# A change to a kernel

A Trainium2 kernel in raw Bass. Each change is traced through the code before it is run; then its result is given, and at the end why.

## The inputs

From the reference program:

~~~python
D_MODEL = 2048
BATCH = 1
SEQ = 256
DEPTH = 2
GRID_W = 64
CTX_LEN = 256
HEAD_DIM = 128
N_Q_HEADS = 8
N_KV_HEADS = 2
Q_PER_KV = N_Q_HEADS // N_KV_HEADS
ATTN_W = N_Q_HEADS * HEAD_DIM
KV_W = N_KV_HEADS * HEAD_DIM
Q_BLOCK = 128
ATTN_SCALE = HEAD_DIM ** -0.5
ROPE_THETA = 10000.0
AXIS_DIM = HEAD_DIM // 2
N_FREQ = AXIS_DIM // 2
CONV_CH = 1024
CONV_WIDTH = 31
CHUNK = 128
SGU_W = D_MODEL
SGU_GROUPS = 8
SGU_GW = SGU_W // SGU_GROUPS
EV_SPLITS = [KV_W, 2 * KV_W, 2 * KV_W + ATTN_W, 2 * KV_W + 2 * ATTN_W,
             2 * KV_W + 2 * ATTN_W + 2 * CONV_CH]
EV_IN = 2 * KV_W + 2 * ATTN_W + 3 * CONV_CH
EV_MIX = ATTN_W + CONV_CH
OD_IN = 3 * SGU_W
N_EVEN = (DEPTH + 1) // 2
N_ODD = DEPTH // 2
EPS = 1e-6
_first_inputs = first_inputs
_narrow_inputs = first_inputs
DEPTH_2 = 1
ATTN_HEADS = 8
ATTN_HEAD_DIM = 128
ATTN_WIDTH = ATTN_HEADS * ATTN_HEAD_DIM
SSM_WIDTH = D_MODEL // 4
SSM_GROUP = 16
SSM_GROUPS = SSM_WIDTH // SSM_GROUP
SSM_STATE = 64
DT_MIN = 1e-3
def setup_inputs(seed=0):
    out = dict(first_inputs(seed))
    for name, value in second_inputs(seed + 1).items():
        if name != "x":
            out[name + "_2"] = value
    return out
def setup_inputs(seed=0):
    import zlib
    import numpy as np
    out = dict(_drawn_inputs(seed))
    spreads = {}
    factors = {'b_ada_2': 8.0,
     'norm1_w_2': 8.0,
     'b_forget_2': 8.0,
     'q_norm_w_2': 8.0,
     'k_norm_w_2': 8.0,
     'ssm_A_re_2': 64.0,
     'ssm_A_im_2': 64.0,
     'ssm_log_dt_2': 64.0,
     'ssm_B_re_2': 64.0,
     'ssm_B_im_2': 64.0,
     'ssm_C_re_2': 64.0,
     'ssm_C_im_2': 64.0,
     'ssm_D_2': 8.0,
     'w_glu_2': 8.0,
     'b_glu_2': 8.0,
     'w_ssm_up_2': 3.148,
     'norm2_w_2': 8.0,
     'w_peer_q_2': 4.836,
     'peer_sub_keys_2': 4.858,
     'peer_u_2': 5.439,
     'peer_v_2': 4.847}
    for name, (base, spread) in spreads.items():
        noise = np.random.default_rng([zlib.crc32(name.encode()), seed]).standard_normal(out[name].shape)
        drawn = base * np.exp(spread * noise) if base else spread * noise
        out[name] = __import__('jax').numpy.asarray(drawn.astype(out[name].dtype))
    for name, factor in factors.items():
        out[name] = (out[name] * factor).astype(out[name].dtype)
    return out
~~~

## The kernel

This version passes the check below. Parts that the changes do not touch are left out, as marked.

~~~python
from contextlib import ExitStack
import concourse.bass as bass
from concourse import mybir
from concourse.alu_op_type import AluOpType as ALU
import numpy as np
F32 = mybir.dt.float32
U32 = mybir.dt.uint32
ACT = mybir.ActivationFunctionType
AX = mybir.AxisListType.X
P = 128
TOK = 256
D = 2048
DT = D // P
EPS = 1e-6
CHUNK = 2048
SLOTS = 4
HEADS = 8
HD = 128
KV = 2
CONV_T = 8
CONV_W = 31
PADW = TOK + CONV_W - 1
SEL = 16
NSLOT = HEADS * SEL
# ... lines 25 to 32 stand in the diff
LATE_FROM = 104
FREED = 32
V_ON_PE = [4 + 5 * i for i in range(8)]
EARLY_DENSE = {8: 0, 12: 1, 16: 2, 20: 3, 24: 4, 28: 5, 25: 6, 29: 7}
PAIRS = P // 2
BSLOTS = 3
FIRST_OUT = NSLOT + 48
DENSE_OUT = 2 * NSLOT - 8
HALF = D // 2
NEG = -1e30
LOWEST = -3.0e38
_hi = float(np.float32(np.floor(2 * np.pi * 2.0 ** 8) / 2.0 ** 8))
_mid = float(np.floor((2 * np.pi - _hi) * 2.0 ** 20) / 2.0 ** 20)
TURN = (_hi, _mid, 2 * np.pi - _hi - _mid)
HALF_TURN = 3.1415925
LN2 = float(np.log(2.0))
LN2_HI = float(np.floor(LN2 * 2.0 ** 14) / 2.0 ** 14)
ROUND = 1.5 * 2.0 ** 23
PIECES = ((0, 4), (4, 4), (8, 4), (12, 3), (15, 1))
FIRST = 14
STREAM = [("first", 16, 1), ("ev", 15, 1), ("kv", 4, 1), ("ez", 9, 1), ("zb", 6, 1), ("ev_out", 16, 1), ("od", 16, 1), ("wv", 16, 1), ("oz", 16, 1), ("od_out", 16, 1), ("w_in", 20, 1), ("v2", 8, 1),
          ("fill0", 1, 1),
          ("glu", 1, 4), ("fill1", 3, 1), ("up0", 1, 4), ("fill2", 1, 1), ("up1", 1, 4), ("fill3", 1, 1), ("up2", 1, 4),
          ("fill4", 1, 1), ("up3", 1, 4), ("fill5", 1, 1), ("attn_up", 8, 2), ("gates", 24, 1), ("w_out", 16, 1), ("peer_q", 16, 1)]
# ... lines 57 to 96 left out
for _n, _w in (("ident", 128), ("ones", 128), ("rot", 128), ("cos", TOK), ("sin", TOK), ("mask", 2 * TOK),
# ... lines 98 to 112 left out
def constants():
# ... lines 114 to 117 left out
    put("ident", np.eye(P))
# ... lines 119 to 129 left out
    put("cos", np.cos(ang))
    put("sin", np.sin(ang))
    qpos = np.arange(2)[None, :, None] * P + np.arange(P)[:, None, None]
    put("mask", np.where(np.arange(TOK)[None, None, :] <= qpos, 0.0, NEG).reshape(P, -1))
    put("halves", np.arange(P)[:, None] // 64 == np.arange(2)[None, :])
    put("iota", np.arange(16.0)[None, :])
    put("iota_keys", np.arange(float(P))[None, :])
    put("head_col", np.arange(33)[None, :] == 1)
    rows = np.arange(P)[:, None]
    put("both_heads", (rows < 2 * HEADS) & (rows % HEADS == np.arange(HEADS)[None, :]))
    put("fold", rows % 32 == np.arange(2 * HEADS)[None, :])
    put("upper", rows < HEADS)
    put("lower", (rows >= HEADS) & (rows < 2 * HEADS))
    put("minus_lower", -1.0 * ((rows >= HEADS) & (rows < 2 * HEADS)))
    return t
def on_pe(n):
    return n in TURN_EARLY or n in TURN_LATE
PE_ROWS = [n for n in range(2 * NSLOT) if on_pe(n)]
def pe_rows_before(n):
    return sum(on_pe(m) for m in range(n))
def dve_rows_before(n):
    return n - pe_rows_before(n)
RING_ROWS = [4 + (NCHUNK + i) % SLOTS for i in range(SLOTS)]
ROW_SLOT, ROW_COUNT, ROW_BEFORE = [], [], []
# ... lines 154 to 160 stand in the diff
def v_on_dve_before(n):
    return n - sum(m < n for m in V_ON_PE)
V_SLOT, V_COUNT, V_BEFORE = [], [], []
for _n in range(2 * NSLOT):
    _last = {_s: max([_m for _m in range(_n) if V_SLOT[_m] == _s], default=-1)
             for _s in range(VSLOTS + (LATE_SLOTS if _n >= LATE_FROM else 0))}
    _slot = min(_last, key=lambda a: _last[a])
    V_BEFORE.append(_last[_slot] if _last[_slot] >= 0 else None)
    V_COUNT.append(V_SLOT.count(_slot) + 1)
    V_SLOT.append(_slot)
def build(nc, xT, ctxT, consts, conds, conds_by_row, vecs, weights, first, ada, keysT, wsT, bs, peer_u, v_rows, v_blocks, out):
    x_kept = nc.dram_tensor("x_kept", (P, 2 * D), F32).ap()
    with ExitStack() as ctx:
        def sb(name, shape, dt=F32):
            return ctx.enter_context(nc.sbuf_tensor(name, shape, dt))
        def sem(name):
            return ctx.enter_context(nc.semaphore(name))
        x = sb("x", [P, DT, TOK])
        x_at = nc.sbuf_base - 4 * DT * TOK
        h = sb("h", [P, DT, TOK])
        proj = sb("proj", [P, 48, TOK])
        ring = sb("ring", [P, SLOTS, CHUNK])
        ring_at = nc.sbuf_base - 4 * SLOTS * CHUNK
        aring = sb("aring", [P, SLOTS, CHUNK])
# ... lines 185 to 188 left out
        vec = sb("vec", [P, D])
# ... lines 190 to 193 left out
        small = sb("small", [P, 192])
        powers = sb("powers", [P, 8, 2, 16])
        seeds = sb("seeds", [P, 2, 16, 16])
        dots = sb("dots", [P, 2, 2, P])
        head_rows = dots[:, :, :, :].rearrange("p a b c -> p a (b c)")
        mix = [nc.alloc_sbuf_tensor_at(f"mix{k}", [P, P // FREED, P, FREED], F32, offset=at) for k, at in enumerate((x_at, ring_at))]
        M = ctx.enter_context(nc.psum_tensor("M", [P, 2048], F32))
        G = [ctx.enter_context(nc.psum_tensor(f"G{i}", [P, 512], F32)) for i in range(2)]
        B6 = ctx.enter_context(nc.psum_tensor("B6", [P, 512], F32))
        B7 = ctx.enter_context(nc.psum_tensor("B7", [P, 512], F32))
        O = [B6, B7]
# ... lines 205 to 207 left out
        def V(name):
            a, w = VEC[name]
            return vec[:, a:a + w]
        def mod(name):
            return mods[:, 16 * MOD[name]:16 * MOD[name] + 16]
        def flat(ap):
            return ap.rearrange("p a b -> p (a b)")
# ... lines 215 to 218 left out
        ident, ones = C("ident"), C("ones")
        def first_bank(e):
            if e < 4:
                return G[e // 2][:, (e % 2) * TOK:(e % 2 + 1) * TOK]
            if e < 12:
                return M[:, (e - 4) * TOK:(e - 3) * TOK]
            return O[(e - 12) // 2][:, (e % 2) * TOK:(e % 2 + 1) * TOK]
# ... lines 226 to 235 left out
        eps = small[:, 8:9]
# ... lines 237 to 246 left out
        gate_weight_sums = [[seeds[:, :, :, :].rearrange("p a b c -> p (a b c)"), dots[:, :, :, :].rearrange("p a b c -> p (a b c)"),
                             cst[:, 384:896], cst[:, 896:1408]],
                            [flat(proj[:, 12 + 2 * k:14 + 2 * k, :]) for k in range(4)]]
        middle_in = {"od": (h, half_sums), "gates": (h, gate_sums), "gates_late": (h, gate_sums),
                     "od_out": (proj[:, 16:32, :], sums_at(0)), "w_out": (proj[:, 0:16, :], sums_at(16))}
        late_squares = flat(proj[:, 32:48, :])
        def weight_sums(name, i):
            if name in ("gates", "gates_late"):
                return gate_weight_sums[i % 2]
            return [sq[:, (i % 2) * D + 512 * k:(i % 2) * D + 512 * (k + 1)] for k in range(4)]
        spare_bank = G[1 - UNIT0["oz"] % 2]
        seven_banks = [M[:, 512 * i:512 * (i + 1)] for i in range(4)] + [B6[:, :], B7[:, :], spare_bank[:, :]]
        middle_banks = {name: seven_banks[0:6] + [G[1 - middle_unit(name) % 2][:, :]] for name in MIDDLE}
        v_tok = [flat(proj[:, 8 * tk:8 * tk + 8, :]) for tk in range(2)]
        v_sums, v_mean, v_std = small[:, 176:184], small[:, 184:186], small[:, 186:188]
        w_re, w_im, tmp4 = proj[:, 36:40, :], proj[:, 40:44, :], proj[:, 44:48, :]
        z_re, z_im = sq[:, 2048:3072], sq[:, 3072:4096]
        scores = [flat(proj[:, 16:24, :]), flat(proj[:, 40:48, :])]
        keys = flat(proj[:, 24:32, :])
        picks = flat(proj[:, 38:39, :]).bitcast(U32)
        gate_w = flat(proj[:, 39:40, :])
        chosen = seeds[:, :, :, :].rearrange("p a b c -> p (a b c)")
        chosen_at = lambda s, tk: chosen[:, s * 256 + tk * P:s * 256 + (tk + 1) * P]
        kept = cst[:, 256:1024]
        kept_idx = lambda s, n: kept[:, (n // P) * 256 + s * P + n % P:(n // P) * 256 + s * P + n % P + 1]
        kept_coef = kept[:, 512:768]
        hot = [vec[:, :].rearrange("p (b s n) -> p b s n", b=2, s=2),
               flat(proj[:, 40:48, :]).rearrange("p (b s n) -> p b s n", b=2, s=2)]
# ... lines 275 to 286 stand in the diff
        turned_row = acc[:, 1, :]
        diag = lambda i: proj[:, 37, (i % 2) * P:(i % 2 + 1) * P]
        h_late = tiles(sq[:, 0:D], DT)
        cond_in = [sem(f"cond_in{i}") for i in range(3)]
        consts_in, vecs_in, ctx_in = sem("consts_in"), sem("vecs_in"), sem("ctx_in")
        x_in = [sem(f"x_in{k}") for k in range(4)]
        shift_done, ctx_scaled = sem("shift_done"), sem("ctx_scaled")
        tables_ready, ssm_c, ssm_taken = sem("tables_ready"), sem("ssm_c"), sem("ssm_taken")
        spatial_in, keys_in = sem("spatial_in"), sem("keys_in")
        w_in = [sem(f"w_in{s}") for s in range(SLOTS)]
        ada_in = [sem(f"ada_in{s}") for s in range(FIRST_SLOTS)]
        unit_done, unit_evac = sem("unit_done"), sem("unit_evac")
        ada_used, scale_done, cond_ready = sem("ada_used"), sem("scale_done"), sem("cond_ready")
        first_scaled, first_done = sem("first_scaled"), sem("first_done")
        dve_step = sem("dve_step")
        sum_in, sum_done, std_ready = sem("sum_in"), sem("sum_done"), sem("std_ready")
        folded, var_in = sem("folded"), sem("var_in")
        group_sums, group_sums_kept = sem("group_sums"), sem("group_sums_kept")
        h_scaled, h_ready, hc_ready = sem("h_scaled"), sem("h_ready"), sem("hc_ready")
        head_sq, head_sums, head_std = sem("head_sq"), sem("head_sums"), sem("head_std")
        head_inv, head_spread, head_used = sem("head_inv"), sem("head_spread"), sem("head_used")
        rot_in, rot_done, qk_ready = sem("rot_in"), sem("rot_done"), sem("qk_ready")
        v_turned, v_ready = sem("v_turned"), sem("v_ready")
        s_done, nmax_ready, exp_done, p_ready = sem("s_done"), sem("nmax_ready"), sem("exp_done"), sem("p_ready")
# ... lines 311 to 329 left out
        picked, dot_done, gelu_done, coef_ready, v_added = (sem("picked"), sem("dot_done"), sem("gelu_done"),
                                                            sem("coef_ready"), sem("v_added"))
        row_turned, row_kept, row_dotted, diag_read = (sem("row_turned"), sem("row_kept"), sem("row_dotted"), sem("diag_read"))
        h_kept = sem("h_kept")
        diag_made, v_summed, first_half_done = sem("diag_made"), sem("v_summed"), sem("first_half_done")
        turned, turned_kept = sem("turned"), sem("turned_kept")
        hot_far, hot_near, hot_weighed = sem("hot_far"), sem("hot_near"), sem("hot_weighed")
        hot_marked = sem("hot_marked")
        spread, mix_in, block_used = sem("spread"), sem("mix_in"), sem("block_used")
# ... lines 339 to 343 left out
        def _(sp):
# ... lines 345 to 375 left out
            for j in range(PAIRS):
# ... lines 377 to 381 left out
                if j == FREED // 2 + BSLOTS:
                    sp.wait_ge(x_stored, 16)
                    sp.dma_start(x_tok, x_kept).then_inc(x_back, 16)
            for i, (part, tk) in enumerate(((0, 0), (1, 0), (1, 1), (0, 1))):
                sp.wait_ge(out_ready, i + 1)
                sp.dma_start(out[tk * P:(tk + 1) * P, part * HALF:(part + 1) * HALF],
                             x_tok[:, tk * D + part * HALF:tk * D + (part + 1) * HALF]).then_inc(stored, 16)
            sp.wait_ge(stored, 64)
        @block.gpsimd
        def _(pool):
# ... lines 392 to 425 left out
            for n in range(2 * NSLOT):
# ... lines 427 to 431 left out
                if before is not None and on_pe(before):
# ... lines 433 to 450 left out
        def _(pe):
            unit_bank = lambda u: G[u % 2]
# ... lines 453 to 535 left out
            def head_rows_spread(n, row=0):
                heads_n[1] += 1
                pe.wait_ge(head_inv, heads_n[1])
                for i in range(2):
                    for c in range(n // 2):
                        at = 32 * c + i
                        mm = nc.tensor.matmul(M[:, 512 * c + i * TOK:512 * c + (i + 1) * TOK],
                                              lhsT=ident[32 * c:32 * c + 32, at:at + 1].to_broadcast([32, P]),
# ... lines 544 to 553 left out
            def attention(base, nk, q_of, k_of, v_of, pt, extra, between={}, copying={}):
# ... lines 555 to 569 left out
                for hh in range(HEADS):
# ... lines 571 to 575 left out
                    for kt in range(nk):
                        for qt in range(2):
                            mm = nc.tensor.transpose(M[:, 1024 + kt * 256 + qt * P:1024 + kt * 256 + (qt + 1) * P],
                                                     att[:, qt * w + kt * P:qt * w + (kt + 1) * P], ident)
# ... lines 580 to 585 left out
                    for kt in range(nk):
                        mm = nc.tensor.matmul(O[hh % 2][:, 0:TOK], lhsT=v_of(hh, kt),
# ... lines 588 to 653 left out
            for g in range(KV):
                for kt in range(4):
                    mm = nc.tensor.transpose(M[:, 1024 + kt * 256 + g * P:1024 + kt * 256 + (g + 1) * P],
                                             kv_vals[:, g, kt * P:(kt + 1) * P], ident)
# ... lines 658 to 666 left out
            def ez_and_mean():
                ez(6)
                pe.wait_ge(unit_evac, UNIT0["ez"] + 7)
                feature_sum(flat(proj[:, 8:16, :]), CONV_T, bank=G[1])
# ... lines 671 to 673 left out
            def zb_and_variance():
                zb(2)
                pe.wait_ge(unit_evac, UNIT0["ez"] + 9)
                feature_sum(flat(proj[:, 16:24, :]), CONV_T, bank=G[1])
# ... lines 678 to 687 left out
            def by_sevens(name, rhs, sums, banks, c, i, k, n_waits):
# ... lines 689 to 694 left out
                for n, (tokens, columns) in enumerate(products):
                    for signal, value in n_waits.get(n, ()):
# ... lines 697 to 703 left out
            def middle_by_sevens(name):
# ... lines 705 to 717 left out
                for f in range(8):
                    for tk in range(2):
                        mm = nc.tensor.transpose(M[:, f * TOK + tk * P:f * TOK + (tk + 1) * P],
                                                 out[2 * tk + f // 4][:, f % 4 * P:(f % 4 + 1) * P], ident)
# ... lines 722 to 774 left out
            for t in range(DT):
                c, at = t % 4, VEC["w_f"][0] + 16 * t
                mm = nc.tensor.matmul(B7[32 * c:32 * c + 32, 0:TOK], lhsT=vec[:, at:at + 32], rhs=h[:, t, :],
# ... lines 778 to 782 left out
            def turn_b():
                pe.wait_ge(ssm_bc, 1)
                for n in range(8):
                    mm = nc.tensor.transpose(M[:, n * P:(n + 1) * P], att[:, n * P:(n + 1) * P], ident)
# ... lines 787 to 831 left out
            values_by_token(0, G)
# ... lines 833 to 867 left out
            for t in range(DT):
                mm = nc.tensor.matmul(M[:, t * P:(t + 1) * P], lhsT=mod("gate3")[:, t:t + 1].to_broadcast([P, P]), rhs=ident,
# ... lines 870 to 872 left out
            def turn_to_tokens(src, n):
                b = n % 4
                half = (b % 2) * 1024
                if n >= 2:
                    pe.wait_ge(ht_copied, n - 1)
                for j in range(8):
                    t, c = (b % 2) * 8 + j, b // 2
                    mm = nc.tensor.transpose(M[:, half + j * P:half + (j + 1) * P], src[:, t, c * P:(c + 1) * P], ident)
                mm.then_inc(ht_done, 1)
            def key_scores(r):
                if r == 0:
                    pe.wait_ge(keys_in, 16)
                pe.wait_ge(unit_evac, UNIT0["peer_q"] + r + 1)
                if r >= 2:
                    pe.wait_ge(sc_copied, r - 1)
                for half in range(2):
                    mm = nc.tensor.matmul(O[r % 2][:, half * P:(half + 1) * P], lhsT=proj[:, r, half * P:(half + 1) * P],
                                          rhs=keys[:, r * P:(r + 1) * P], start=True, stop=True)
                mm.then_inc(sc_done, 1)
            dense("peer_q", [h], count=1, fresh=3)
            pe.wait_ge(g3_ready, 1)
            for r in range(1, 16):
                dense("peer_q", [h], first=r, count=1)
                key_scores(r - 1)
                if r <= 8:
                    turn_to_tokens(h if r <= 4 else x, r - 1)
            key_scores(15)
# ... lines 900 to 913 stand in the diff
                if n >= 2:
                    pe.wait_ge(mix_in, n - 1)
                far, near = hot[tk][:, g % 2, 0, :], hot[tk][:, g % 2, 1, :]
                for k in range(4):
                    mm = nc.tensor.matmul(G[n % 2][:, k * P:(k + 1) * P], lhsT=far[:, k * P:(k + 1) * P],
                                          rhs=near[:, k * P:(k + 1) * P], start=True, stop=True)
                mm.then_inc(spread, 1)
            def turn_and_dot(n):
                k, tk = pe_rows_before(n), n // NSLOT
                pe.wait_ge(u_in[ROW_SLOT[n]], 16 * ROW_COUNT[n])
                for half in range(2):
                    if k > 0:
                        pe.wait_ge(row_kept, 2 * k - 1 + half)
                    for j in range(8 * half, 8 * half + 8):
                        mm = nc.tensor.transpose(M[:, j * P:(j + 1) * P], u_slot(n)[:, j * P:(j + 1) * P], ident)
                    mm.then_inc(row_turned, 1)
                if k >= 2:
                    pe.wait_ge(diag_read, k - 1)
                if n >= NSLOT + SEL:
                    pe.wait_ge(h_kept, 1)
                for j in range(DT):
                    if j % 8 == 0:
                        pe.wait_ge(row_kept, 2 * k + 1 + j // 8)
                    tokens = h_late[:, j, :] if n >= NSLOT + SEL else h[:, j, tk * P:(tk + 1) * P]
                    mm = nc.tensor.matmul(O[k % 2][:, 0:P], lhsT=turned_row[:, j * P:(j + 1) * P], rhs=tokens,
                                          start=(j == 0), stop=(j == DT - 1))
                mm.then_inc(row_dotted, 1)
            def rows_on_pe(first, last):
                for n in range(first, last):
                    if on_pe(n):
                        turn_and_dot(n)
            pe.wait_ge(ht_copied, 8)
            rows_on_pe(0, 7 * SEL)
            turn_picks(0)
            rows_on_pe(7 * SEL, NSLOT + SEL)
            turn_coefs(0)
            for n in range(NSLOT + SEL, 2 * NSLOT):
                if on_pe(n):
# ... lines 952 to 958 stand in the diff
                if half == 0:
                    pe.wait_ge(diag_made, i + 1)
                    pe.wait_ge(v_in[V_SLOT[n]], 16 * V_COUNT[n])
                mm = nc.tensor.matmul(O[half][:, 0:512], lhsT=diag(i), rhs=v_slots[V_SLOT[n]][:, half * 512:(half + 1) * 512],
                                      start=(i == 0), stop=(i == len(V_ON_PE) - 1))
                if half:
                    mm.then_inc(v_summed, 1)
            def dense_rows(j, tk, halves=(0, 1)):
                for half in halves:
                    at = (j % 2) * HALF + half * 512
                    mm = nc.tensor.matmul(M[:, tk * HALF + half * 512:tk * HALF + (half + 1) * 512],
                                          lhsT=mix[tk][:, j // FREED, :, j % FREED], rhs=blocks[j // 2 % BSLOTS][:, at:at + 512],
                                          start=(j == 0), stop=(j == P - 1))
                return mm
            def block_here(i):
                pe.wait_ge(block_in[i % BSLOTS], 16 * (i // BSLOTS + 1))
            pe.wait_ge(diag_read, len(PE_ROWS))
            for g in range(P // 4):
                spread_coefs(1, g)
                if g % 4 >= 2:
                    add_row(g // 4, g % 4 - 2)
                if g in EARLY_DENSE:
                    block_here(EARLY_DENSE[g] // 4)
                    dense_rows(EARLY_DENSE[g] // 2, 0, [EARLY_DENSE[g] % 2])
            pe.wait_ge(mix_in, P // 2)
# ... lines 984 to 1001 left out
        def _(act):
            def leave(u, dst, func, i=0, per=0, scale=1.0, bias=0.0):
                act.wait_ge(unit_done, u + 1 + i)
                nc.scalar.activation(dst, G[u % 2][:, 0:TOK], func, bias=bias, scale=scale).then_inc(unit_evac, 1)
# ... lines 1006 to 1031 left out
            def modulate(nth, shift, after={}):
                for t in range(DT):
# ... lines 1034 to 1043 left out
                    if not nth and t + 1 in COLUMNS_ON_PE:
                        act.wait_ge(group_sums, COLUMNS_ON_PE.index(t + 1) + 1)
                        nc.scalar.activation(column_sums, B7[:, 0:TOK], ACT.Copy).then_inc(group_sums_kept, 1)
# ... lines 1047 to 1053 left out
            def softmax_steps(base, nk, pt, scale, between={}):
                w = nk * P
                def exps(hh):
# ... lines 1057 to 1059 left out
                    for qt in range(2):
                        src = M[:, qt * w:(qt + 1) * w] if nk == 4 else att[:, qt * w:(qt + 1) * w]
                        nc.scalar.activation(att[:, qt * w:(qt + 1) * w], src, ACT.Exp, bias=small[:, 2 + qt:3 + qt],
                                                 scale=scale, accum_out=small[:, 4 + qt:5 + qt]).then_inc(exp_done, 1)
                exps(0)
                for hh in range(HEADS):
# ... lines 1066 to 1068 left out
                    nc.scalar.activation(pt, M[:, 1024:1024 + nk * 256], ACT.Copy).then_inc(pt_copied, 1)
# ... lines 1070 to 1074 left out
            act.dma_start(vec[:, 0:256], vecs[:, 0:256]).then_inc(vecs_in, 16)
# ... lines 1076 to 1083 left out
            nc.scalar.activation(small[:, 10:11], eps, ACT.Sqrt)
# ... lines 1085 to 1087 left out
            modulate(0, mod("shift0"), {
                2: lambda: act.dma_start(vec[:, 256:NVEC], vecs[:, 256:NVEC]).then_inc(vecs_in, 16),
# ... lines 1090 to 1092 left out
            for e in range(FIRST):
# ... lines 1094 to 1097 left out
                if e < 4:
                    dst, func = (kv_keys if e < 2 else kv_vals)[:, e % 2, 0:TOK], ACT.Copy
                else:
                    dst, func = proj[:, 4 + e, :], (ACT.Copy if e < 12 else ACT.Sigmoid)
# ... lines 1102 to 1106 left out
            def modulate_ctx(first):
                for t in range(first, first + 8):
                    nc.scalar.activation(hc[:, t, :], hc[:, t, :], ACT.Identity, bias=mod("shift0c")[:, t:t + 1],
                                         scale=small[:, 176 + t:177 + t]).then_inc(hc_ready, 1)
# ... lines 1111 to 1114 left out
            leave_many(u + 6, 0, 2, ACT.Copy)
            act.wait_ge(ctx_scaled, 1)
            modulate_ctx(0)
            leave_many(u + 8, 2, 1, ACT.Copy)
            modulate_ctx(8)
            leave_many(u + 9, 3, 5, ACT.Copy)
# ... lines 1121 to 1125 left out
            for t in range(4):
                leave(UNIT0["kv"] + t, (kv_keys if t < 2 else kv_vals)[:, t % 2, TOK:2 * TOK], ACT.Copy)
# ... lines 1128 to 1132 left out
            nc.scalar.activation(sq[:, 3072:4096], M[:, 1024:2048], ACT.Copy).then_inc(v_ready, 1)
# ... lines 1134 to 1142 left out
            def zb_and_std():
                zb(2)
                std(CONV_T * P, count=2, bank=G[1])
# ... lines 1146 to 1160 left out
            nc.scalar.activation(small[:, 64:96], small[:, 64:96], ACT.Sin).then_inc(trig_out, 1)
# ... lines 1162 to 1182 left out
            nc.scalar.activation(part_sums, B6[:, 0:TOK], ACT.Copy, scale=1.0 / 32).then_inc(group_sums_kept, 1)
# ... lines 1184 to 1188 left out
            leave_many(u, 0, 4, ACT.Copy)
            act.wait_ge(group_sums, len(COLUMNS_ON_PE) + 2)
            nc.scalar.activation(f_parts, B7[:, 0:TOK], ACT.Copy).then_inc(group_sums_kept, 1)
            def copy_b():
                act.wait_ge(ssm_bt, 1)
                nc.scalar.activation(sq[:, 0:1024], M[:, 0:1024], ACT.Copy).then_inc(ssm_btc, 1)
            def gelu_y(q):
                act.wait_ge(ssm_yd, q + 1)
                nc.scalar.activation(proj[:, q, :], proj[:, q, :], ACT.Gelu).then_inc(ssm_g, 1)
            copy_b()
            leave_many(u + 4, 4, 1, ACT.Copy)
# ... lines 1200 to 1203 left out
            for q in range(1, 4):
                leave_many(u + 5 * q, 5 * q, 5, ACT.Copy)
                gelu_y(q - 1)
            def values_by_token(part, banks):
                act.wait_ge(unit_done, UNIT0["v2"] + 4 * part + 4)
                for tk in range(2):
                    at = 20 + 4 * tk + 2 * part
                    nc.scalar.activation(flat(proj[:, at:at + 2, :]), banks[tk][:, 0:512], ACT.Copy).then_inc(unit_evac, 2)
            values_by_token(0, G)
# ... lines 1213 to 1216 left out
            leave(UNIT0["fill0"], proj[:, 44, :], ACT.Copy)
            for t in range(4):
                leave(UNIT0["glu"] + t, proj[:, 28 + t, :], ACT.Sigmoid, bias=V("b_glu")[:, t:t + 1])
            leave_many(UNIT0["fill1"], 45, 2, ACT.Copy)
            leave(UNIT0["fill1"] + 2, proj[:, 47, :], ACT.Copy)
            def ssm_up(first):
                for n in range(4 * first, 4 * first + 4):
                    leave(UNIT0[f"up{first}"] + n % 4, sq[:, n * TOK:(n + 1) * TOK] if n < 8 else proj[:, 20 + n, :], ACT.Copy)
            softmax_steps(8, 2, sq[:, 2048:2560], 1.0,
                          {0: lambda: ssm_up(0), 1: lambda: leave(UNIT0["fill2"], proj[:, 36, :], ACT.Copy),
                           2: lambda: ssm_up(1), 3: lambda: leave(UNIT0["fill3"], proj[:, 37, :], ACT.Copy),
                           4: lambda: ssm_up(2), 5: lambda: leave(UNIT0["fill4"], proj[:, 38, :], ACT.Copy),
                           6: lambda: ssm_up(3), 7: lambda: leave(UNIT0["fill5"], proj[:, 39, :], ACT.Copy)})
# ... lines 1230 to 1233 left out
            for n in range(8):
                leave(UNIT0["attn_up"] + n, sq[:, (8 + n) * TOK:(9 + n) * TOK], ACT.Copy)
            leave_many(UNIT0["attn_up"] + 8, 20, 4, ACT.Copy)
            leave_many(UNIT0["attn_up"] + 12, 40, 4, ACT.Copy)
# ... lines 1238 to 1245 left out
            act.dma_start(keys, keysT).then_inc(keys_in, 16)
            std(D)
            modulate(3, mod("shift3"))
            def keep_scores(r):
                act.wait_ge(sc_done, r + 1)
                for tk in range(2):
                    ins = nc.scalar.activation(scores[tk][:, r * P:(r + 1) * P], O[r % 2][:, tk * P:(tk + 1) * P], ACT.Copy)
                ins.then_inc(sc_copied, 1)
            def to_tokens(dst, n):
                act.wait_ge(ht_done, n + 1)
                b = n % 4
                half = (b % 2) * 1024
                nc.scalar.activation(dst[:, (b // 2) * D + half:(b // 2) * D + half + 1024], M[:, half:half + 1024],
                                     ACT.Copy).then_inc(ht_copied, 1)
            leave(UNIT0["peer_q"], proj[:, 0, :], ACT.Copy)
            for r in range(1, 16):
                leave(UNIT0["peer_q"] + r, proj[:, r, :], ACT.Copy)
                keep_scores(r - 1)
                if r <= 8:
                    to_tokens(sq if r <= 4 else flat(acc[:, :, :]), r - 1)
            keep_scores(15)
            def gate_exp(tk):
                act.wait_ge(gexp_in, tk + 1)
                g = gate_w[:, tk * P:(tk + 1) * P]
# ... lines 1270 to 1283 stand in the diff
                both = hot[0][:, g % 2, :, :]
                for s in range(2):
                    for k in range(4):
                        ins = nc.scalar.activation(both[:, s, k * P:(k + 1) * P], C("iota_keys"), ACT.Abs,
                                                   bias=kept_idx(s, 4 * g + k), scale=-1.0)
                ins.then_inc(hot_far, 1)
                act.wait_ge(hot_far, g + 1)
                b = both.rearrange("p s n -> p (s n)")
                nc.scalar.activation(b, b, ACT.Relu, bias=ones[:, 0:1], scale=-1.0).then_inc(hot_near, 1)
                act.wait_ge(hot_near, g + 1)
                for k in range(4):
                    ins = nc.scalar.activation(both[:, 0, k * P:(k + 1) * P], both[:, 0, k * P:(k + 1) * P], ACT.Copy,
                                               scale=kept_coef[:, 4 * g + k:4 * g + k + 1])
                ins.then_inc(hot_weighed, 1)
            def keep_mix(tk, g):
                act.wait_ge(spread, tk * (P // 4) + g + 1)
                nc.scalar.activation(mix[tk][:, :, 4 * g:4 * g + 4, :],
                                     G[g % 2][:, :].rearrange("p (t a j) -> p a t j", t=4, a=P // FREED), ACT.Copy).then_inc(mix_in, 1)
            def keep_row(n):
                k = pe_rows_before(n)
                for half in range(2):
                    act.wait_ge(row_turned, 2 * k + half + 1)
                    if half == 0 and k > 0:
                        act.wait_ge(row_dotted, k)
                    nc.scalar.activation(turned_row[:, half * 1024:(half + 1) * 1024], M[:, half * 1024:(half + 1) * 1024],
                                         ACT.Copy).then_inc(row_kept, 1)
            def rows_on_pe(first, last):
                for n in range(first, last):
                    if on_pe(n):
                        keep_row(n)
            act.wait_ge(x_stored, 16)
            rows_on_pe(0, 6 * SEL)
            gate_exp(0)
            rows_on_pe(6 * SEL, 7 * SEL)
            keep_picks(0)
            rows_on_pe(7 * SEL, NSLOT)
            dots_gelu(0)
            nc.scalar.activation(h_late, h[:, :, P:2 * P], ACT.Copy).then_inc(h_kept, 1)
            rows_on_pe(NSLOT, NSLOT + SEL)
            keep_coefs(0)
            act.wait_ge(turned_kept, 2)
            for n in range(NSLOT + SEL, 2 * NSLOT):
                if on_pe(n):
                    keep_row(n)
                    for g in spreads_after(n):
# ... lines 1329 to 1339 stand in the diff
                far = hot[1][:, g % 2, 0, :]
                for k in range(4):
                    n = P + 4 * g + k
                    ins = nc.scalar.activation(far[:, k * P:(k + 1) * P], far[:, k * P:(k + 1) * P], ACT.Copy,
                                               scale=kept_coef[:, n:n + 1])
                ins.then_inc(hot_weighed, 1)
            def make_diag(i):
                n = V_ON_PE[i]
                if i >= 2:
                    act.wait_ge(v_summed, i - 1)
                nc.scalar.activation(diag(i), ident, ACT.Copy, scale=dots[:, 1, n // NSLOT, n % NSLOT:n % NSLOT + 1]).then_inc(diag_made, 1)
            act.wait_ge(turned_kept, 4)
            weigh_hot(0)
            for g in range(P // 4):
                if g % 4 == 0:
                    make_diag(g // 4)
                if g + 1 < P // 4:
                    weigh_hot(g + 1)
                keep_mix(1, g)
        @block.vector
        def _(dve):
            V_ = nc.vector
            counts = {}
            def step(ins, on=None):
                s, key = (dve_step, "step") if on is None else (on, on.name)
                counts[key] = counts.get(key, 0) + 1
                ins.then_inc(s, 1)
                dve.wait_ge(s, counts[key])
# ... lines 1368 to 1407 left out
            def head_inverse(n, row=0):
                counts["head"] = counts.get("head", 0) + 1
                dve.wait_ge(head_std, counts["head"])
                step(V_.reciprocal(head_rows[0:16 * n, row, :], head_rows[0:16 * n, row, :]), on=head_inv)
            def head_scale(src, n, weight):
                counts["spread"] = counts.get("spread", 0) + 1
# ... lines 1414 to 1422 left out
            def softmax(base, nk, scale, finish, between={}, waiting={}):
                w = nk * P
                probs = att[:, 0:2 * w].rearrange("p (a b) -> p a b", a=2)
                def maxima(hh):
# ... lines 1427 to 1433 left out
                    step(V_.tensor_reduce(small[:, 0:2], s, AX, ALU.max))
                    step(V_.tensor_scalar(small[:, 2:4], small[:, 0:2], -scale, None, ALU.mult), on=nmax_ready)
                maxima(0)
                for hh in range(HEADS):
                    dve.wait_ge(exp_done, 2 * (base + hh + 1))
                    step(V_.reciprocal(small[:, 6:8], small[:, 4:6]))
                    step(V_.tensor_scalar(probs[:, 0, :], probs[:, 0, :], small[:, 6:7], None, ALU.mult))
                    step(V_.tensor_scalar(probs[:, 1, :], probs[:, 1, :], small[:, 7:8], None, ALU.mult), on=p_ready)
# ... lines 1442 to 1446 left out
                    finish(hh, O[hh % 2][:, 0:TOK])
# ... lines 1448 to 1450 left out
            S = lambda a: small[:, a:a + 16]
# ... lines 1452 to 1496 left out
            def later_tables():
# ... lines 1498 to 1535 left out
                step(V_.tensor_scalar(small[:, 9:10], V("q_norm_2"), HD ** -0.5, None, ALU.mult))
# ... lines 1537 to 1654 left out
            def conv_centre():
                centre(conv, CONV_T, 3, bank=G[1])
# ... lines 1657 to 1672 left out
            def add_residual(name, k, added=None, kept=sq):
                t, n = PIECES[k]
                dve.wait_ge(unit_evac, UNIT0[name] + t + n)
                xs, squares = flat(x[:, t:t + n, :]), kept[:, t * TOK:(t + n) * TOK]
# ... lines 1677 to 1833 left out
            for i in range(2, 8):
                sum_weights("od_out", i)
                if i == 2:
                    add_residual("od_out", 0, added=att, kept=late_squares)
# ... lines 1838 to 1841 left out
            add_residual("od_out", 1, added=att, kept=late_squares)
            add_residual("od_out", 2, added=att, kept=late_squares)
            ada_part(6, 12, 4)
            add_residual("od_out", 3, added=att, kept=late_squares)
            add_residual("od_out", 4, added=att, kept=late_squares)
# ... lines 1847 to 1903 left out
            step(head_scale(queries, 8, small[:, 9:10]), on=qk_ready)
# ... lines 1905 to 1956 left out
            for i in range(8):
                sum_weights("w_out", i)
                if i == 3:
                    add_residual("w_out", 0, kept=late_squares)
# ... lines 1961 to 1967 left out
            for k in range(1, len(PIECES)):
                add_residual("w_out", k, kept=late_squares)
# ... lines 1970 to 1979 left out
            sif = small[:, 16:48].rearrange("p (s k) -> p s k", s=2)
            half_i, half_f = small[:, 48:80].bitcast(U32), small[:, 80:112]
            gsum, number = small[:, 112:128], small[:, 128:144]
# ... lines 1983 to 1996 left out
            def name_experts(tk, hh):
                here = slice(hh * SEL, (hh + 1) * SEL)
                pair3 = scores[tk][:, 2 * hh * P:(2 * hh + 2) * P].rearrange("p (a b) -> p a b", a=16)
                step(V_.tensor_copy(small[:, 16:48], si[tk][:, 2 * hh * SEL:(2 * hh + 2) * SEL]))
# ... lines 2001 to 2003 left out
                for s in range(2):
# ... lines 2005 to 2007 left out
                    step(V_.tensor_reduce(chosen_at(s, tk)[:, here], pair3, AX, ALU.add))
                step(V_.scalar_tensor_tensor(out=number, in0=chosen_at(0, tk)[:, here], scalar=128.0,
                                             in1=chosen_at(1, tk)[:, here], op0=ALU.mult, op1=ALU.add))
# ... lines 2011 to 2037 left out
            def dot(n):
                dve.wait_ge(u_in[ROW_SLOT[n]], 16 * ROW_COUNT[n])
                tk, s = n // NSLOT, n % NSLOT
                V_.tensor_tensor_reduce(out=u_slot(n), in0=sq[:, tk * D:(tk + 1) * D], in1=u_slot(n), scale=1.0, scalar=0.0,
                                        op0=ALU.mult, op1=ALU.add, accum_out=dots[:, 0, tk, s:s + 1]).then_inc(dot_done, 1)
            def read_diagonal(n):
# ... lines 2044 to 2048 left out
                V_.tensor_tensor_reduce(out=att[:, D:D + P], in0=O[k % 2][:, 0:P], in1=ident, scale=1.0, scalar=0.0,
                                        op0=ALU.mult, op1=ALU.add, accum_out=dots[:, 0, tk, s:s + 1]).then_inc(diag_read, 1)
            def coefficients(tk):
                dve.wait_ge(gelu_done, tk + 1)
                step(tt(dots[:, 1, tk, :], dots[:, 0, tk, :], gate_w[:, tk * P:(tk + 1) * P], ALU.mult), on=coef_ready)
            def v_add(n):
                tk = n // NSLOT
                y = total[:, tk * HALF:(tk + 1) * HALF]
                c = dots[:, 1, tk, n % NSLOT:n % NSLOT + 1]
# ... lines 2058 to 2064 left out
            def one_hots(g):
                if g >= 2:
                    dve.wait_ge(spread, P // 4 + g - 1)
                both = hot[1][:, g % 2, :, :].rearrange("p s (k n) -> p s k n", k=4)
                where = kept[:, 256:512].rearrange("p (s n) -> p s n", s=2)[:, :, 4 * g:4 * g + 4]
                keys_of_all = C("iota_keys").unsqueeze(1).unsqueeze(1).to_broadcast([P, 2, 4, P])
                V_.tensor_tensor(both, keys_of_all, where.unsqueeze(3).to_broadcast([P, 2, 4, P]),
                                 ALU.is_equal).then_inc(hot_marked, 1)
            for part in range(4):
                pick_part(part)
            dve.wait_ge(ht_copied, 4)
            parts, shares = 4, {}
            for n in range(2 * NSLOT):
                if not on_pe(n):
                    dot(n)
                for m in PE_ROWS:
                    if READ_BEHIND[m] == n:
                        read_diagonal(m)
                if parts < 8 * HEADS and (n % 2 == 1 if n < SEL else n % 4 == 0):
                    pick_part(parts)
                    parts += 1
                    if parts % (4 * HEADS) == 0:
                        shares[n + 12] = parts // (4 * HEADS) - 1
                if n in shares:
# ... lines 2089 to 2100 stand in the diff
                y, x_half = total[:, tk * HALF:(tk + 1) * HALF], x_tok[:, tk * D:tk * D + HALF]
                step(tt(y, y, att[:, 0:HALF], ALU.mult))
                step(tt(x_half, x_half, y, ALU.add), on=out_ready)
            def finish_dense(tk):
                y, x_half = total[:, 0:HALF], x_tok[:, tk * D + HALF:(tk + 1) * D]
                step(tt(y, M[:, tk * HALF:(tk + 1) * HALF], att[:, HALF:D], ALU.mult))
                step(tt(x_half, x_half, y, ALU.add), on=out_ready)
            def add_sums_of_rows():
                dve.wait_ge(v_summed, len(V_ON_PE))
                dve.wait_ge(v_added, v_on_dve_before(NSLOT))
                for half in range(2):
                    y = total[:, half * 512:(half + 1) * 512]
                    step(tt(y, y, O[half][:, 0:512], ALU.add))
            for n in range(P // 4 + len(V_ON_PE), 2 * NSLOT):
                if n == NSLOT + 8:
                    add_sums_of_rows()
                if n == FIRST_OUT:
                    dve.wait_ge(x_back, 16)
                    finish_gathered(0)
                if n == DENSE_OUT:
                    dve.wait_ge(first_half_done, 1)
                    finish_dense(0)
                if n == DENSE_OUT + 6:
                    dve.wait_ge(block_used, PAIRS)
# ... lines 2125 to 2162 left out
        if any(w is m for m in (u_, od_out_, w_out_)):
# ... lines 2164 to 2216 left out
~~~

## The check

Each version is built for the chip and then run in the instruction-level simulator with its race detector on. The run must end, and the outputs must be finite and agree with the reference within bounds. A version can fail by a data race, a semaphore race, a deadlock, NaN or inf, wrong values, a read of memory that it has not written, or a refusal by the build. The simulator fills memory that was never written with NaN and refuses most reads of bytes that still belong to an earlier tile. The race detector takes semaphore waits and drains, with what follows from them, as order. Queue order serves between TensorE's matmuls and transposes, except in the row-tile case below; on another engine it does not order a compute instruction's write after an earlier compute instruction's read, whatever the distance. It also counts as data races, when nothing orders them, two engines on one PSUM bank and 32-partition quadrant, reads included; two matmuls from different row tiles of one tiling mode into one bank and quadrant; and two Pool instructions in which different Q7 cores both read or both write the same 16 partitions, the cores being counted from each operand's start partition. A wait on an engine's compute instruction covers its earlier compute instructions. Most reads of SBUF or PSUM bytes last written under another tensor's name are refused, padding included.

## Change 1, to the kernel above

~~~diff
--- before.py
+++ after.py
@@ -25,8 +25,11 @@
 EARLY = 24
 TURN_EARLY = range(26, 144, 4)
 TURN_LATE = range(144, 246, 5)
-FREE_BEHIND = 4
+FREE_BEHIND = {n: 4 if n in TURN_EARLY else 6 for n in [*TURN_EARLY, *TURN_LATE]}
+LAST_ON_PE = max(TURN_LATE)
+PICKS_TURNED = LAST_ON_PE - 5
 READ_BEHIND = {n: n + (6 if n in TURN_EARLY else 8) for n in [*TURN_EARLY, *TURN_LATE]}
+READ_BEHIND[LAST_ON_PE] = 255
 EXP_AT = 222
 VSLOTS = 5
 LATE_SLOTS = 4
@@ -154,7 +157,7 @@
 for _n in range(2 * NSLOT):
     _free = [0, 1, 2, 3, 8] if _n < EARLY else ([0, 1, 2, 3] + RING_ROWS + [8] if _n < NSLOT else range(8))
     _last = {_s: max([_m for _m in range(_n) if ROW_SLOT[_m] == _s], default=-1) for _s in _free}
-    _slot = min(_free, key=lambda a: _last[a] + (FREE_BEHIND if on_pe(_last[a]) else 0))
+    _slot = min(_free, key=lambda a: _last[a] + FREE_BEHIND.get(_last[a], 0))
     ROW_BEFORE.append(_last[_slot] if _last[_slot] >= 0 else None)
     ROW_COUNT.append(ROW_SLOT.count(_slot) + 1)
     ROW_SLOT.append(_slot)
@@ -275,12 +278,15 @@
         blocks = [sq[:, 0:D], sq[:, D:2 * D], flat(proj[:, 40:48, :])]
         v_slots = [acc[:, 0, 0:HALF], acc[:, 0, HALF:D], acc[:, 1, 0:HALF], acc[:, 1, HALF:D], flat(proj[:, 32:36, :])]
         v_slots += [flat(mix[1][:, 0, FREED * k:FREED * (k + 1), :]) for k in range(LATE_SLOTS)]
-        total = vec
-        x_tok = flat(x[:, :, :])
         def spreads_after(n):
             late = pe_rows_before(2 * NSLOT) - pe_rows_before(NSLOT + SEL)
             i = pe_rows_before(n) - pe_rows_before(NSLOT + SEL)
             return range(P // 4 * i // late, P // 4 * (i + 1) // late)
+        groups_by_then = spreads_after(PICKS_TURNED)[-1] + 1
+        turned_picks = [G[0][:, 0:2 * P], G[groups_by_then % 2][:, 0:2 * P]]
+        turned_coefs = [G[1][:, 0:P], O[1][:, 0:P]]
+        total = vec
+        x_tok = flat(x[:, :, :])
         def u_slot(n):
             s = ROW_SLOT[n]
             return vec[:, :] if s == 8 else (aring[:, s, :] if s < 4 else ring[:, s - 4, :])
@@ -900,14 +906,12 @@
             pe.wait_ge(sc_copied, 16)
             def turn_picks(tk):
                 pe.wait_ge(picked, HEADS * (tk + 1))
-                if tk == 1:
-                    pe.wait_ge(mix_in, P // 4)
                 for s in range(2):
-                    mm = nc.tensor.transpose(G[0][:, s * P:(s + 1) * P], chosen_at(s, tk), ident)
+                    mm = nc.tensor.transpose(turned_picks[tk][:, s * P:(s + 1) * P], chosen_at(s, tk), ident)
                 mm.then_inc(turned, 1)
             def turn_coefs(tk):
                 pe.wait_ge(coef_ready, tk + 1)
-                nc.tensor.transpose(G[1][:, 0:P], dots[:, 1, tk, :], ident).then_inc(turned, 1)
+                nc.tensor.transpose(turned_coefs[tk], dots[:, 1, tk, :], ident).then_inc(turned, 1)
             def spread_coefs(tk, g):
                 pe.wait_ge(hot_weighed, tk * (P // 4) + g + 1)
                 n = tk * (P // 4) + g
@@ -952,7 +956,10 @@
                     turn_and_dot(n)
                     for g in spreads_after(n):
                         spread_coefs(0, g)
-            turn_picks(1)
+                if n == PICKS_TURNED:
+                    pe.wait_ge(mix_in, groups_by_then - 1)
+                    turn_picks(1)
+                    pe.wait_ge(turned_kept, 3)
             turn_coefs(1)
             def add_row(i, half):
                 n = V_ON_PE[i]
@@ -1270,14 +1277,14 @@
                 nc.scalar.activation(g, g, ACT.Exp).then_inc(gexp_out, 1)
             def keep_picks(tk):
                 act.wait_ge(turned, 2 * tk + 1)
-                nc.scalar.activation(kept[:, tk * 256:(tk + 1) * 256], G[0][:, 0:256], ACT.Copy).then_inc(turned_kept, 1)
+                nc.scalar.activation(kept[:, tk * 256:(tk + 1) * 256], turned_picks[tk], ACT.Copy).then_inc(turned_kept, 1)
             def dots_gelu(tk):
                 act.wait_ge(dot_done, dve_rows_before(NSLOT * (tk + 1)))
                 act.wait_ge(diag_read, pe_rows_before(NSLOT * (tk + 1)))
                 nc.scalar.activation(dots[:, 0, tk, :], dots[:, 0, tk, :], ACT.Gelu).then_inc(gelu_done, 1)
             def keep_coefs(tk):
                 act.wait_ge(turned, 2 * tk + 2)
-                nc.scalar.activation(kept_coef[:, tk * P:(tk + 1) * P], G[1][:, 0:P], ACT.Copy).then_inc(turned_kept, 1)
+                nc.scalar.activation(kept_coef[:, tk * P:(tk + 1) * P], turned_coefs[tk], ACT.Copy).then_inc(turned_kept, 1)
             def one_hots(g):
                 if g >= 2:
                     act.wait_ge(spread, g - 1)
@@ -1329,11 +1336,13 @@
                         one_hots(g)
                         if g > 0:
                             keep_mix(0, g - 1)
+                if n == PICKS_TURNED:
+                    keep_picks(1)
                 if n == EXP_AT:
                     gate_exp(1)
+                    nc.scalar.activation(small[:, 1:2], small[:, 0:1], ACT.Gelu)
+            dots_gelu(1)
             keep_mix(0, P // 4 - 1)
-            keep_picks(1)
-            dots_gelu(1)
             keep_coefs(1)
             def weigh_hot(g):
                 act.wait_ge(hot_marked, g + 1)
@@ -2089,12 +2098,14 @@
                     share_picks(shares[n])
                 if n == NSLOT + SEL - 1:
                     coefficients(0)
+            dve.wait_ge(turned_kept, 3)
+            one_hots(0)
+            one_hots(1)
             coefficients(1)
-            dve.wait_ge(turned_kept, 4)
-            dve.wait_ge(mix_in, P // 4)
             in_burst = [n for n in range(P // 4 + len(V_ON_PE)) if n not in V_ON_PE]
             for g in range(P // 4):
-                one_hots(g)
+                if g >= 2:
+                    one_hots(g)
                 v_add(in_burst[g])
             def finish_gathered(tk):
                 dve.wait_ge(v_added, v_on_dve_before(NSLOT * (tk + 1)))
~~~

### Trace

1. The hunks, in order.
   - Constants: `FREE_BEHIND` becomes a dict (4 early, 6 late). `LAST_ON_PE`, `PICKS_TURNED` and `READ_BEHIND[LAST_ON_PE] = 255` are new.
   - Slot choice: `FREE_BEHIND.get(_last[a], 0)`.
   - Allocation: `turned_picks` and `turned_coefs` name regions of G[0], G[1] and O[1]. `total` and `x_tok` move down.
   - PE: `turn_picks` and `turn_coefs` use those regions. `turn_picks(1)` moves into the late row loop, between waits on `mix_in` and `turned_kept`.
   - ACT: both keeps use the new regions. `keep_picks(1)` moves to row 239, a small Gelu is added at row 222, and `dots_gelu(1)` moves before `keep_mix(0, 31)`.
   - DVE: waits for `turned_kept` 4 and `mix_in` 32 become one wait for 3. `one_hots(0)` and `one_hots(1)` precede `coefficients(1)`.

2. Numbers. `TURN_EARLY` is 26..142, 30 rows; `TURN_LATE` is 144..244, 21 rows; 51 in all. `LAST_ON_PE` = 244, `PICKS_TURNED` = 239, which is a PE row (144 + 5·19). `spreads_after(144)` is range(0, 1). `spreads_after(239)` is range(608//21, 640//21) = 28, 29. `spreads_after(244)` is 30, 31. So `groups_by_then` = 30, and `turned_picks[1]` is G[0][:, 0:256].

3. Slot choice. `_last` of -1 gives `.get(-1, 0)` = 0, as `on_pe(-1)` gave before. Rows before 144 choose as before. Late rows may choose other slots, but `ROW_BEFORE`, `ROW_COUNT` and `ROW_SLOT` all come from the same choice. The loads' waits (around `if before is not None and on_pe(before):`) are partly left out, and are keyed by `before`. A load depends only on earlier rows, so no forward dependence appears.

4. Diagonal of row 244 (k = 50, bank O[0]): it is read after `dot(255)`, the last trip. Row 239 is read at 247, so `diag_read` still rises in row order. No later PE row needs that bank back. `pe.wait_ge(diag_read, len(PE_ROWS))` asks for 51 and gets it.

5. Does PE overwrite group 28 in G[0] with the picks? After spreads 28 (G[0]) and 29 (G[1]) PE waits for `mix_in` >= 29, which is groups 0..28 copied. ACT at row 239 issues one_hots(28), keep_mix 27, one_hots(29), keep_mix 28, and only then `keep_picks(1)`. The value 29 arrives without `keep_picks(1)`. ACT reads group 29 from G[1], another bank. That closes it.

6. Can row 239 deadlock? PE waits for `picked` >= 16. DVE's parts start at 4, gain 8 before row 16, then one every fourth row, reaching 64 at row 220. DVE up to 220 reads diagonals of rows at most 209, all before PE's stop. PE increments `turned` to 3 (after 1 and 2 from the first half). ACT's `keep_picks(1)` waits for exactly 2·1+1 = 3 and raises `turned_kept` to 3, and PE continues. DVE's diagonal at 247 needs row 239's products, issued before the stop. No cycle.

7. Row 244: spread 30 writes G[0] again. PE has waited for `turned_kept` 3, so ACT's read of the picks is over. Its own wait is `mix_in` >= 29. Spread 31 in G[1] waits for 30, which is keep_mix 29. Both hold.

8. `keep_picks(1)` writes kept[:, 256:512], cst columns 512..767, earlier than before. By the table that is cos and sin; concurrent ACT `one_hots` reads kept[:, 0:256], 512.. for coefficients and `iota_keys`, which lies past the mask. No overlap.

9. `turn_coefs(1)` writes O[1][:, 0:128]. The last dotted row there is 239 (k = 49). PE waits for `coef_ready` 2, which follows `gelu_done` 2, which follows 51 diagonal reads. Next writer: `add_row(0, 1)` at g = 3. It follows `hot_weighed` >= 33, raised by ACT after `keep_coefs(1)`; a wait on ACT's compute instruction covers its earlier compute instructions. `start=(i == 0)` makes that group overwrite, which agrees with the Trainium skill's PSUM page: the first matmul of a group clears its written bits.

10. ACT's reorder: `dots_gelu(1)` waits for DVE dots and diagonals, then `keep_mix(0, 31)` reads G[1], while the coefficients now land in O[1]. So PE may transpose while ACT reads G[1] without sharing a bank. `spread_coefs(1, 0)` has n = 32 and waits for `mix_in` 31; n = 33 waits for 32. Reuse of G[0] and G[1] is ordered, and so is the first early dense read of mix[0] at g = 8.

11. Removed `dve.wait_ge(mix_in, P // 4)`: `total` is `vec`, and `hot[0]` is `vec` too. Can `v_add(0)` overwrite one-hots that PE still reads? Rows in the burst are below 40, so tk = 0 and y is vec[:, 0:1024]. `hot[0]` with g odd is vec[:, 1024:2048]; g even is vec[:, 0:1024]. The last even group is 30. `coefficients(1)` waits for `gelu_done` 2; that instruction follows `keep_mix(0, 30)`, which waited for `spread` 31, so PE has read group 30. ACT's own writes of group 30 are covered as well. Group 31 may still be in use, but only in the other half.

12. When is the upper half first touched? Rows from 128 up, after the burst. DVE's `one_hots(2)` waits for `spread` >= 33, past group 31's matmuls. Ordered. The inner lines of `v_add` are left out; its printed y is confined to one half.

13. `one_hots(0)` and `one_hots(1)` write `hot[1]`, proj 40..47, which are also `scores[1]`. The `turned_kept` 3 wait passes through `picked` 16, after the experts were named; pair sums there run through `step`, which waits. kept[:, 256:512] is written before `turned_kept` 3. They fill distinct halves g%2, and `one_hots(2)` waits for `spread` 33 before reusing the first. `hot_marked` counts stay in order.

14. Removed wait for `turned_kept` 4: DVE writes no `kept` and no `dots[:, 1]` after `coefficients(1)` in the printed lines. ACT's `weigh_hot` still waits for 4 itself.

15. The added Gelu reads small[:, 0:1] and writes small[:, 1:2]. `tensor_reduce(small[:, 0:2], ...)` wrote both, with ordered waits through `nmax_ready`, so the bytes are finite and written. Printed pick scratch starts at column 16; further scratch names in left-out lines cannot be checked. Nothing printed reads column 1 later.

16. New names: `G`, `O` and `pe_rows_before` exist before `turned_picks`; shapes are [128, 256] and [128, 128], matching their copies. Riskiest is `v_add(0)` into vec[:, 0:1024] without the old `mix_in` wait; `dve.wait_ge(gelu_done, tk + 1)` closes it, because `keep_mix(0, 30)` precedes `dots_gelu(1)`. No fault was found, so a pass is forecast, with small doubt over the left-out scratch and load lines.

Verdict before the run: it passes the check (chance of passing: 86 in 100).

### Result

The version passed the check. It also gave the right result on a Trainium2 chip.

## Why change 1 passed

A near version failed with a data race:

~~~text
PsumBankConflict: PSUM bank conflict (core 0): PE WRITE(B6) and the earlier DVE READ(B6) both use PSUM bank 6, partitions 0-31, and nothing orders them: the earlier instruction is DVE instruction #2514 and engine PE is only synchronized with DVE instructions through #2505.
Prior Instruction I-17643 : DVE TENSOR_TENSOR_REDUCE wait:S[diag_read]>=48 out=[dt.float32@att_set+2048:[[2288, 128], [1, 128]], dt.float32@dots_set+234:[[512, 128], [1, 1]]] in=[dt.float32@B6_set:[[512, 128], [1, 128]], dt.float32@cst_set:[[1614, 128], [1, 128]], 0, 1] isa_opcode=174 verify=True op_name=TENSOR_TENSOR_REDUCE rd1_en=True subdim=0 shape=CustomDveShape.TTSS imm2=0.0 row=1 perf_max=0 stateful=False 
[cut]
~~~

From that version to this one:

~~~diff
--- before.py
+++ after.py
@@ -279,12 +279,13 @@
         v_slots = [acc[:, 0, 0:HALF], acc[:, 0, HALF:D], acc[:, 1, 0:HALF], acc[:, 1, HALF:D], flat(proj[:, 32:36, :])]
         v_slots += [flat(mix[1][:, 0, FREED * k:FREED * (k + 1), :]) for k in range(LATE_SLOTS)]
-        turned_picks = [G[0][:, 0:2 * P], O[0][:, 2 * P:4 * P]]
-        turned_coefs = [G[1][:, 0:P], O[1][:, 2 * P:3 * P]]
-        total = vec
-        x_tok = flat(x[:, :, :])
         def spreads_after(n):
             late = pe_rows_before(2 * NSLOT) - pe_rows_before(NSLOT + SEL)
             i = pe_rows_before(n) - pe_rows_before(NSLOT + SEL)
             return range(P // 4 * i // late, P // 4 * (i + 1) // late)
+        groups_by_then = spreads_after(PICKS_TURNED)[-1] + 1
+        turned_picks = [G[0][:, 0:2 * P], G[groups_by_then % 2][:, 0:2 * P]]
+        turned_coefs = [G[1][:, 0:P], O[1][:, 0:P]]
+        total = vec
+        x_tok = flat(x[:, :, :])
         def u_slot(n):
             s = ROW_SLOT[n]
@@ -957,5 +958,7 @@
                         spread_coefs(0, g)
                 if n == PICKS_TURNED:
+                    pe.wait_ge(mix_in, groups_by_then - 1)
                     turn_picks(1)
+                    pe.wait_ge(turned_kept, 3)
             turn_coefs(1)
             def add_row(i, half):
~~~

The move that could most easily break is `turn_picks(1)` running inside the row loop, straight after row 239. Row 239 has k = 49, so its `pe.wait_ge(diag_read, k - 1)` covers 48 diagonals, k = 0..47. Row 234 (k = 48) was dotted into O[0], which is B6, and its diagonal is read only at DVE row 242.

The near version put the picks in `O[0][:, 2 * P:4 * P]`. The message's earlier read is of B6 with output at `dots_set+234`, column 128 + 106, which is row 234. PE was synchronized only through #2505, and the read is #2514. The PE instruction is not named, but PE's other later writes to B6 wait for that diagonal (row 244 for 49, `add_row` for 51), which leaves the transpose of `turn_picks(1)`. Separate columns do not help: the check, as stated, and the Trainium skill's PSUM page both count bank and 32-partition quadrant.

The passing version uses G[0], since `groups_by_then` is 30. `pe.wait_ge(mix_in, groups_by_then - 1)` asks for 29, so group 28, the last in G[0], has been copied; group 29 sits in G[1]. `pe.wait_ge(turned_kept, 3)` then holds PE until the picks are copied, before spread 30 reuses G[0]. O[1] takes the coefficients only after all 51 diagonals, through `coef_ready`.

The trace in hindsight. Step 5 decided it, with step 7 for the reuse of G[0]: the wait for 29 and the wait for 3 close both sides of the new transposes. Step 9 closed the same hazard on O[1] for the coefficients. Step 16 named `v_add(0)` as the riskiest access, while the near run shows the failure at the picks' bank, which the trace had closed. Steps 3, 6, 8, 11 and 15 rest partly on left-out lines: the loads' waits, the increments of `picked`, part of the constant table, the body of `v_add` and other scratch in `small`. The pass settles these doubts for the simulator; the stated right result on the chip is separate evidence.

To carry over. When a PSUM write is moved earlier into a loop that alternates banks, count which rows' reads the writer has waited for at that trip, and check by bank and quadrant: free columns in a bank still being read are not free.
